# A change to a kernel

A Trainium2 kernel in Tile for eight cores. Each change is traced through the code before it is run; then its result is given, and at the end why.

## The inputs

From the reference program:

~~~python
D_MODEL = 1024
BATCH = 1
SEQ = 512
DEPTH = 2
N_META = 16
N_A_LAYERS = DEPTH // 2
N_B_LAYERS = DEPTH - N_A_LAYERS
POOL_WINDOWS = (2, 4, 8, 16)
POOL_GROUP = D_MODEL // len(POOL_WINDOWS)
SB_HEADS = 16
SB_HEAD_DIM = D_MODEL // SB_HEADS
Q_BLOCK = 128
PEER_HEADS = 8
PEER_N_KEYS = 128
PEER_N_EXPERTS = PEER_N_KEYS * PEER_N_KEYS
PEER_TOPK = 16
PEER_QUERY_DIM = 256
PEER_HALF = PEER_QUERY_DIM // 2
PEER_CHUNK = 16
EPS = 1e-6
kernel_name = "yoco_pool_stickbreak_peer"
_drawn_inputs = setup_float32
def setup_float32(seed: int = 0) -> dict:
    key = jax.random.key(0)
    ks = jax.random.split(key, 16)
    f = jnp.float32
    D = D_MODEL
    nrm = lambda k, shape, s: jax.random.normal(k, shape, f) * s
    return {
        "x": jax.random.normal(ks[0], (BATCH, SEQ, D), f),
        "meta_tokens": nrm(ks[1], (N_META, D), 1.0),
        "norm_mix": 1.0 + nrm(ks[2], (DEPTH, D), 0.02),
        "norm_ffn": 1.0 + nrm(ks[3], (DEPTH, D), 0.02),
        "pool_w": nrm(ks[4], (N_A_LAYERS, len(POOL_WINDOWS), POOL_GROUP, POOL_GROUP), POOL_GROUP ** -0.5),
        "pool_scale": 0.5 + nrm(ks[5], (N_A_LAYERS, D), 0.05),
        "kv_norm": 1.0 + nrm(ks[6], (D,), 0.02),
        "w_kv": nrm(ks[7], (D, 2 * D), D ** -0.5),
        "k_norm": 1.0 + nrm(ks[8], (SB_HEAD_DIM,), 0.02),
        "w_q": nrm(ks[9], (N_B_LAYERS, D, D), D ** -0.5),
        "q_norm": 1.0 + nrm(ks[10], (N_B_LAYERS, SB_HEAD_DIM), 0.02),
        "w_o": nrm(ks[11], (N_B_LAYERS, D, D), D ** -0.5),
        "peer_wq": nrm(ks[12], (DEPTH, D, PEER_HEADS * PEER_QUERY_DIM), D ** -0.5),
        "peer_keys": nrm(ks[13], (DEPTH, PEER_HEADS, 2, PEER_N_KEYS, PEER_HALF), PEER_HALF ** -0.5),
        "peer_u": nrm(ks[14], (DEPTH, PEER_N_EXPERTS, D), D ** -0.5),
        "peer_v": nrm(ks[15], (DEPTH, PEER_N_EXPERTS, D), 0.25),
    }
def setup_float32(seed=0):
    import zlib
    import numpy as np
    out = dict(_drawn_inputs(seed))
    spreads = {}
    factors = {'norm_mix': 2.785, 'kv_norm': 3.449, 'k_norm': 6.424, 'q_norm': 6.15}
    for name, (base, spread) in spreads.items():
        noise = np.random.default_rng([zlib.crc32(name.encode()), seed]).standard_normal(out[name].shape)
        drawn = base * np.exp(spread * noise) if base else spread * noise
        out[name] = __import__('jax').numpy.asarray(drawn.astype(out[name].dtype))
    for name, factor in factors.items():
        out[name] = (out[name] * factor).astype(out[name].dtype)
    return out
def setup_inputs():
    return {k: jnp.asarray(v).astype(jnp.bfloat16) for k, v in setup_float32(0).items()}
~~~

## The kernel

This version passes the check below.

~~~python
import numpy as np
import ml_dtypes
import concourse.bass as bass
from concourse import mybir
BF = mybir.dt.bfloat16
F32 = mybir.dt.float32
U32 = mybir.dt.uint32
AF = mybir.ActivationFunctionType
OP = mybir.AluOpType
AX = mybir.AxisListType
GROUPS = [list(range(8))]
NEG = -30000.0
EPS = 1e-6
WINDOWS = (2, 4, 8, 16)
ROWN = [16, 8, 5, 4, 3, 2, 2, 2]
NCAND = 50
TIE = 1e-4
def input_shard_spec():
    core = ("core_a", "core_b", "hbm")
    return {
        "peer_u": (None, core, None),
        "peer_v": (None, core, None),
        "w_q": (None, None, core),
    }
def _band_tables():
    band = np.zeros((8, 96, 4, 66), np.float32)
    rc = np.zeros((8, 66, 4), np.float32)
    for r in range(8):
        rows = {}
        for k in range(16):
            if r > 0:
                rows[16 + 64 * r - 16 + k] = k
            rows[k] = 80 + k
        for k in range(64):
            rows[16 + 64 * r + k] = 16 + k
        for c in range(66):
            pos = 16 + 64 * r + c if c < 64 else 2 * r + (c - 64)
            for g, w in enumerate(WINDOWS):
                cnt = min(pos + 1, w)
                for p in range(pos - cnt + 1, pos + 1):
                    band[r, rows[p], g, c] += 1.0
                band[r, rows[pos], g, c] -= cnt
                rc[r, c, g] = 1.0 / cnt
    return band, rc
def kernel(tc, ins, outs):
    from contextlib import ExitStack
    with ExitStack() as es:
        _body(tc, ins, outs, es)
def _body(tc, ins, outs, es):
    nc = tc.nc
    bf = ml_dtypes.bfloat16
    out = outs[0]
    pid = nc.sync.partition_id()
    consts = es.enter_context(tc.sbuf_pool(name="consts", bufs=1))
    big = es.enter_context(tc.sbuf_pool(name="big", bufs=1))
    wk = es.enter_context(tc.sbuf_pool(name="wk", bufs=1))
    st = es.enter_context(tc.sbuf_pool(name="st", bufs=2))
    un = es.enter_context(tc.sbuf_pool(name="un", bufs=3))
    ch = es.enter_context(tc.sbuf_pool(name="ch", bufs=2))
    dr = es.enter_context(tc.tile_pool(name="dr", bufs=2, space=bass.MemoryType.DRAM))
    mm = es.enter_context(tc.psum_pool(name="mm", bufs=2))
    ps = es.enter_context(tc.psum_pool(name="ps", bufs=4))
    ident = np.eye(128, dtype=np.float32)
    cb = np.zeros((128, 128 * 5), np.float32)
    cb[:, 0:128] = ident
    cb[:, 128:256] = np.arange(128)[None, :]
    cb[:, 256:384] = np.where(np.arange(128)[None, :] < np.arange(128)[:, None], 0.0, NEG)
    for a in range(2):
        cb[64 * a:64 * a + 64, 384 + 64 * a:384 + 64 * a + 64] = 1.0 / 64
    for k in range(128):
        u_, h_ = (k % 64) // 16, k % 8
        cb[k, 512 + u_ * 32 + h_ * 4:512 + u_ * 32 + h_ * 4 + 4] = 1.0
    qs_np = np.zeros((128, 17 + 8), np.float32)
    qm_np = np.zeros((16, 17 + 32), np.float32)
    for t in range(64):
        for hg in range(2):
            qs_np[hg * 64 + t, t // 4] = 1.0
            qs_np[hg * 64 + t, 17 + (t % 4) * 2 + hg] = 1.0
    for t in range(2):
        for hd in range(8):
            qm_np[t * 8 + hd, 16] = 1.0
            qm_np[t * 8 + hd, 17 + t * 8 + hd] = 1.0
    band_np, rc_np = _band_tables()
    cb_d = nc.inline_tensor(cb.astype(bf), name="c_bf")
    qs_d = nc.inline_tensor(qs_np, name="c_qs")
    qm_d = nc.inline_tensor(qm_np, name="c_qm")
    band_d = nc.inline_tensor(band_np.reshape(8, 96, 264).astype(bf), name="c_band")
    rc_d = nc.inline_tensor(rc_np.reshape(8, 264), name="c_rc")
    x = ins["x"]
    meta = ins["meta_tokens"]
    xin = wk.tile([96, 1024], BF, name="xin", tag="S1")
    hal = ((pid + 7) % 8) * 64 + 48
    nc.sync.dma_start(out=xin[16:80, :], in_=x[0, bass.ds(pid * 64, 64), :])
    nc.sync.dma_start(out=xin[0:16, :], in_=x[0, bass.ds(hal, 16), :])
    nc.scalar.dma_start(out=xin[80:96, :], in_=meta[:, :])
    xown = wk.tile([66, 1024], BF, name="xown", tag="act")
    nc.sync.dma_start(out=xown[0:64, :], in_=x[0, bass.ds(pid * 64, 64), :])
    nc.sync.dma_start(out=xown[64:66, :], in_=meta[bass.ds(pid * 2, 2), :])
    cbt = consts.tile([128, 640], BF, name="cbt")
    nc.scalar.dma_start(out=cbt[:], in_=cb_d[:, :])
    identb = cbt[:, 0:128]
    iota = cbt[:, 128:256]
    maskneg = cbt[:, 256:384]
    blk64 = cbt[:, 384:512]
    sel = cbt[:, 512:640]
    qs = consts.tile([128, 25], F32, name="qs")
    nc.gpsimd.dma_start(out=qs[:], in_=qs_d[:, :])
    qm = consts.tile([16, 49], F32, name="qm")
    nc.gpsimd.dma_start(out=qm[:], in_=qm_d[:, :])
    qsb = consts.tile([128, 17], BF, name="qsb")
    qmb = consts.tile([16, 17], BF, name="qmb")
    nc.gpsimd.tensor_copy(out=qsb[:], in_=qs[:, 0:17])
    nc.gpsimd.tensor_copy(out=qmb[:], in_=qm[:, 0:17])
    band = consts.tile([96, 4, 66], BF, name="band")
    nc.sync.dma_start(out=band[:], in_=band_d[bass.ds(pid, 1), :, :].rearrange("o p (g t) -> (o p) g t", g=4))
    rc = consts.tile([66, 4], F32, name="rc")
    nc.sync.dma_start(out=rc[:], in_=rc_d[bass.ds(pid, 1), :].rearrange("o (t g) -> (o t) g", g=4))
    mhalf = consts.tile([128, 1], F32, name="mhalf")
    nc.vector.memset(mhalf[:], -0.5)
    def bcast(ap1024, rows, name, tag):
        t = consts.tile([rows, 1024], BF, name=name, tag=tag)
        nc.gpsimd.dma_start(out=t[:], in_=ap1024.broadcast_to([rows, 1024]))
        return t
    g_mix0 = bcast(ins["norm_mix"][0:1, :], 96, "g_mix0", "gA")
    pw = wk.tile([128, 4, 2, 256], BF, name="pw", tag="split")
    nc.gpsimd.dma_start(out=pw[:], in_=ins["pool_w"][0].rearrange("g (k p) d -> p g k d", p=128))
    psc = wk.tile([66, 1024], BF, name="psc", tag="S2")
    nc.gpsimd.dma_start(out=psc[:], in_=ins["pool_scale"][0:1, :].broadcast_to([66, 1024]))
    g_ffn0 = bcast(ins["norm_ffn"][0:1, :], 66, "g_ffn0", "gC")
    def load_wq(layer, after=None, lazy=False):
        t = big.tile([128, 8, 2048], BF, name="wq", tag="wq")
        if after is not None:
            nc.gpsimd.tensor_copy(out=t[:, 0, 0:2048:512], in_=after[:, 0:4, 0, 0])
        src = ins["peer_wq"][layer].rearrange("(q d) n -> q d n", d=8)
        kt = wk.tile([128, 16, 128], BF, name="knat", tag="qT")
        nc.sync.dma_start(out=kt[:], in_=ins["peer_keys"][layer].rearrange("h p (m r) c -> (h p m) r c", r=16))
        def part(k):
            nc.sync.dma_start(out=t[:, :, 512 * k:512 * k + 512], in_=src[:, :, 512 * k:512 * k + 512])
        if lazy:
            return t, kt, part
        for k in range(4):
            part(k)
        return t, kt
    def load_v(layer, after=None):
        t = big.tile([128, 16, 1024], BF, name="vw")
        if after is not None:
            nc.gpsimd.tensor_copy(out=t[0:1, 0:16:4, 0:1], in_=after)
        src = ins["peer_v"][layer].rearrange("(i p) d -> p i d", p=128)
        for k in range(0, 16, 4):
            nc.sync.dma_start(out=t[:, k:k + 4, :], in_=src[:, k:k + 4, :])
        return t
    def load_u(layer, lazy=False):
        ut = big.tile([128, 4, 2048, 2], BF, name="ut", tag="ut")
        ut32 = ut[:].rearrange("q b e p -> q b (e p)").bitcast(F32)
        src = ins["peer_u"][layer].rearrange("(e r) (a f) -> a r e f", r=32, a=4)
        blocks = {}
        def part(k):
            t = blocks[k] = un.tile([128, 8, 256], BF, name="unat", tag="unat")
            for a in range(4):
                nc.sync.dma_start(out=t[32 * a:32 * a + 32, :, :], in_=src[a, :, 8 * k:8 * k + 8, :])
        def flip(k):
            t32 = blocks[k][:].rearrange("q e f -> q (e f)").bitcast(F32).rearrange("q (e c b) -> q e b c", e=8, b=4)
            o32 = ut32[:, :, 256 * k:256 * k + 256].rearrange("q b (e r) -> q e b r", e=8)
            for b in range(4):
                nc.vector.transpose(out=o32[:, :, b, :], in_=t32[:, :, b, :])
        if lazy:
            return ut, part, flip
        for k in range(8):
            part(k)
            flip(k)
        return ut
    def transpose_k(kt):
        t = wk.tile([128, 16, 128], BF, name="keysT", tag="keysT")
        tv = t[:].rearrange("c h n -> c (h n)").rearrange("c (q r) -> c r q", r=16)
        for b in range(2):
            p = ps.tile([128, 8, 128], BF, name="ps")
            for k in range(8):
                nc.tensor.transpose(p[:, k, :], kt[:, b * 8 + k, :], identb)
            nc.any.tensor_copy(out=tv[:, b * 8:(b + 1) * 8, :], in_=p[:])
        return t
    def rstd_of(src, rows, junk):
        ss = st.tile([rows, 1], F32, name="ss")
        nc.scalar.activation(junk[:], src, AF.Square, accum_out=ss[:])
        nc.vector.tensor_scalar(ss[:], ss[:], 1.0 / 1024, EPS, OP.mult, OP.add)
        r = st.tile([rows, 1], F32, name="rs")
        nc.gpsimd.tensor_tensor(out=r[:], in0=ss[:], in1=mhalf[0:rows, :], op=OP.pow)
        return r
    def rstd_sum(T, n=2):
        ss = st.tile([T, 1], F32, name="ss")
        nc.vector.reduce_sum(out=ss[:], in_=ssq[0:T, 0:n], axis=AX.X)
        nc.vector.tensor_scalar(ss[:], ss[:], 1.0 / 1024, EPS, OP.mult, OP.add)
        r = st.tile([T, 1], F32, name="rs")
        nc.gpsimd.tensor_tensor(out=r[:], in0=ss[:], in1=mhalf[0:T, :], op=OP.pow)
        return r
    def to_T(hn, T):
        p = ps.tile([128, 8, 128], BF, name="ps")
        for d in range(8):
            nc.tensor.transpose(p[:, d, 0:T], hn[:, d * 128:(d + 1) * 128], identb[0:T, 0:T])
        t = wk.tile([128, 8, T], BF, name="hnT", tag="hnT")
        nc.vector.tensor_copy(out=t[:], in_=p[:, :, 0:T])
        return t
    def allgather(dst, src, pattern="R p k t -> S p R k t"):
        with tc.collective(replica_groups=GROUPS, shared_outs=[dst], sems=1) as cc:
            (recv,) = cc.sems
            inc = cc.remote_dma_broadcast_einops(dst, src, remote_sem=recv, repeat=pattern)
            cc.wait_inc(recv, inc, acquire=[dst])
    def alltoall(dst, src, pattern="R p S f -> S p R f"):
        with tc.collective(replica_groups=GROUPS, shared_outs=[dst], sems=1) as cc:
            (recv,) = cc.sems
            inc = cc.remote_dma_broadcast_einops(dst, src, remote_sem=recv, rearrange=pattern)
            cc.wait_inc(recv, inc, acquire=[dst])
    u0, upart, flip = load_u(0, lazy=True)
    wq0, kn0, wpart = load_wq(0, lazy=True)
    for k in range(4):
        wpart(k)
    for k in range(3):
        upart(k)
    hn0 = wk.tile([96, 1024], BF, name="hn0", tag="hn")
    r0 = rstd_of(xin[:], 96, hn0)
    hf0 = wk.tile([96, 1024], F32, name="hf0", tag="qf")
    scratch = big.tile([96, 2, 1024], BF, name="vw")
    hl0 = scratch[:, 0]
    pooled = wk.tile([128, 2, 8, 66], BF, name="pooled", tag="hnT2")
    h = wk.tile([66, 1024], F32, name="h")
    ssq = wk.tile([66, 4], F32, name="ssq")
    hnj = wk.tile([66, 1024], BF, name="hnj", tag="rr")
    with tc.manual_schedule(engines={mybir.EngineType.PE, mybir.EngineType.DVE, mybir.EngineType.Activation}):
        pb, pm = {}, {}
        for s in range(7):
            if s < 4:
                g = s
                sl = slice(g * 256, g * 256 + 256)
                nc.vector.scalar_tensor_tensor(out=hf0[:, sl], in0=xin[:, sl], scalar=r0[:], in1=g_mix0[:, sl],
                                               op0=OP.mult, op1=OP.mult)
                nc.scalar.copy(hn0[:, sl], hf0[:, sl])
            if 1 <= s < 5:
                g = s - 1
                sl = slice(g * 256, g * 256 + 256)
                nc.vector.tensor_tensor(out=hl0[:, sl], in0=hf0[:, sl], in1=hn0[:, sl], op=OP.subtract)
                pb[g] = ps.tile([128, 2, 66], F32, name="ps")
                for k in range(2):
                    c0 = g * 256 + k * 128
                    nc.tensor.matmul(pb[g][:, k, :], lhsT=hn0[:, c0:c0 + 128], rhs=band[:, g, :], start=True, stop=False)
                    nc.tensor.matmul(pb[g][:, k, :], lhsT=hl0[:, c0:c0 + 128], rhs=band[:, g, :], start=False, stop=True)
                nc.scalar.copy(pooled[:, 0, 2 * g:2 * g + 2, :], pb[g][:])
            if 2 <= s < 6:
                g = s - 2
                nc.vector.tensor_tensor(out=pooled[:, 1, 2 * g:2 * g + 2, :], in0=pb[g][:],
                                        in1=pooled[:, 0, 2 * g:2 * g + 2, :], op=OP.subtract)
                pm[g] = ps.tile([66, 256], F32, name="ps")
                for k in range(4):
                    nc.tensor.matmul(pm[g][:], lhsT=pooled[:, k // 2, 2 * g + k % 2, :], rhs=pw[:, g, k % 2, :],
                                     start=(k == 0), stop=(k == 3))
            if s >= 3:
                g = s - 3
                sl = slice(g * 256, g * 256 + 256)
                tmp = st.tile([66, 256], F32, name="mixs")
                nc.vector.scalar_tensor_tensor(out=tmp[:], in0=pm[g][:], scalar=rc[:, g:g + 1], in1=psc[:, sl],
                                               op0=OP.mult, op1=OP.mult)
                eng = nc.gpsimd if g < 3 else nc.vector
                eng.tensor_tensor(out=h[:, sl], in0=tmp[:], in1=xown[:, sl], op=OP.add)
                nc.scalar.activation(hnj[:, sl], h[:, sl], AF.Square, accum_out=ssq[:, g:g + 1])
    early = transpose_k(kn0)
    todo = list(range(8))
    def turn(layer, n=1):
        for _ in range(n):
            if layer == 0 and todo:
                k = todo.pop(0)
                flip(k)
                if k + 3 < 8:
                    upart(k + 3)
    def fold_load():
        gl = consts.tile([18, 128], BF, name="gl")
        nc.sync.dma_start(out=gl[0:8, :], in_=ins["norm_mix"][1].rearrange("(k p) -> k p", p=128))
        nc.sync.dma_start(out=gl[8:16, :], in_=ins["kv_norm"].rearrange("(k p) -> k p", p=128))
        for a in range(2):
            nc.sync.dma_start(out=gl[16:17, a * 64:a * 64 + 64], in_=ins["q_norm"][0:1, :])
            nc.sync.dma_start(out=gl[17:18, a * 64:a * 64 + 64], in_=ins["k_norm"][:].unsqueeze(0))
        wqk = wk.tile([128, 2, 8, 128], BF, name="wqk", tag="keysT")
        wva = wk.tile([128, 8, 128], BF, name="wva", tag="hnT2")
        wqa = [wqk[:, 0], wqk[:, 1], wva[:]]
        wkv = ins["w_kv"].rearrange("(k p) c -> p k c", p=128)
        nc.sync.dma_start(out=wqa[0], in_=ins["w_q"][0].rearrange("(k p) c -> p k c", p=128))
        nc.sync.dma_start(out=wqa[1], in_=wkv[:, :, bass.ds(pid * 128, 128)])
        nc.sync.dma_start(out=wqa[2], in_=wkv[:, :, bass.ds(pid * 128 + 1024, 128)])
        return gl, wqa
    def fold(gl, wqa):
        pg = ps.tile([128, 18], BF, name="ps")
        nc.tensor.transpose(pg[:], gl[:], identb[0:18, 0:18])
        gT = consts.tile([128, 18], F32, name="gT")
        nc.vector.tensor_copy(out=gT[:], in_=pg[:])
        gqk = consts.tile([128, 1], F32, name="gqk")
        nc.vector.tensor_tensor(out=gqk[:], in0=gT[:, 16:17], in1=gT[:, 17:18], op=OP.mult)
        for m in range(3):
            gb = gT[:, (0 if m == 0 else 8):(8 if m == 0 else 16)].unsqueeze(2).to_broadcast([128, 8, 128])
            nc.vector.tensor_tensor(out=wqa[m], in0=wqa[m], in1=gb, op=OP.mult)
        return wqa, gqk
    later = {}
    def peer(layer, h, T, wq, knat, utiles, vw, gffn, done):
        NT = 8 * T
        fine = layer == 0
        hn = wk.tile([T, 1024], BF, name="hn", tag="hn")
        r = rstd_sum(T, 4 if fine else 2)
        every = wk.tile([128, 8, 8, T], BF, name="every", tag="every")
        hnT = hnT2 = None
        if fine:
            hf = wk.tile([T, 1024], F32, name="hf", tag="qf")
            hl = scratch[0:T, 1]
            hnT2 = wk.tile([128, 2, 8, T], BF, name="hnT2", tag="hnT2")
            half = lambda x, y: x.rearrange("t (q d) -> t q d", d=8)[:, :, 4 * y:4 * y + 4]
            with tc.manual_schedule(engines={mybir.EngineType.PE, mybir.EngineType.DVE, mybir.EngineType.Activation}):
                p = [ps.tile([128, 8, 128], BF, name="ps") for _ in range(2)]
                def turned(s_, y):
                    src = (hn[:], hl)[s_]
                    for d in range(4 * y, 4 * y + 4):
                        nc.tensor.transpose(p[s_][:, d, 0:T], src[:, d:1024:8], identb[0:T, 0:T])
                for y in range(2):
                    nc.vector.scalar_tensor_tensor(out=half(hf[:], y), in0=half(h[0:T, :], y), scalar=r[:],
                                                   in1=half(gffn[0:T, :], y), op0=OP.mult, op1=OP.mult)
                    nc.scalar.copy(half(hn[:], y), half(hf[:], y))
                    turned(0, y)
                for y in range(2):
                    nc.vector.tensor_tensor(out=half(hl, y), in0=half(hf[:], y), in1=half(hn[:], y), op=OP.subtract)
                    turned(1, y)
                nc.scalar.copy(hnT2[:, 0], p[0][:, :, 0:T])
                nc.vector.tensor_copy(out=hnT2[:, 1], in_=p[1][:, :, 0:T])
            allgather(every[:], hnT2[:, 0])
        else:
            hnT = wk.tile([128, 8, T], BF, name="hnT", tag="hnT")
            nc.vector.scalar_tensor_tensor(out=hn[:], in0=h[0:T, :], scalar=r[:], in1=gffn[0:T, :], op0=OP.mult, op1=OP.mult)
            p = ps.tile([128, 8, 128], BF, name="ps")
            for d in range(8):
                nc.tensor.transpose(p[:, d, 0:T], hn[:, d:1024:8], identb[0:T, 0:T])
            nc.vector.tensor_copy(out=hnT[:], in_=p[:, :, 0:T])
            allgather(every[:], hnT[:])
        keysT = early if fine else transpose_k(knat)
        with tc.manual_schedule(engines={mybir.EngineType.PE, mybir.EngineType.DVE, mybir.EngineType.Activation,
                                        mybir.EngineType.SP}):
            experts(layer, h, T, wq, keysT, utiles, vw, hnT, hnT2, every, done)
    def experts(layer, h, T, wq, keysT, utiles, vw, hnT, hnT2, every, done):
        fine = layer == 0
        ut = utiles
        act = wk.tile([128, 16, 8, T], BF, name="act", tag="act")
        wide = T == 64
        umm = {}
        made = []
        def unit():
            z = len(made)
            made.append(z)
            if wide:
                i, hf = z - z % 2, z % 2
                if hf == 0:
                    umm[0] = mm.tile([128, 2, 512], F32, name="mm")
                p = umm[0]
                for k in range(8):
                    nc.tensor.matmul(p[:, hf, :], lhsT=ut[:, k // 2, z * 128:(z + 1) * 128, k % 2],
                                     rhs=every[:, :, k, :], start=(k == 0), stop=(k == 7))
                if hf == 1:
                    nc.scalar.activation(act[:, i:i + 2, :, :].rearrange("j i r t -> j i (r t)"), p[:], AF.Gelu)
                return
            p = mm.tile([128, 2, 512], F32, name="mm")
            for hf in range(2):
                for k in range(8):
                    nc.tensor.matmul(p[:, hf, 0:264], lhsT=ut[:, k // 2, z * 128:(z + 1) * 128, k % 2],
                                     rhs=every[:, hf * 4:hf * 4 + 4, k, :], start=(k == 0), stop=(k == 7))
            nc.scalar.activation(act[:, z, :, :].rearrange("j (f r) t -> j f (r t)", f=2), p[:, :, 0:264], AF.Gelu)
        qT = wk.tile([128, 2, 2, 8, T], BF, name="qT", tag="qT")
        nt = 2 if fine else 1
        NQ = (T + 3) // 4
        sets = [(128, 4)] + ([(16, 1)] if fine else [])
        S = [wk.tile([128, 2, 4, 128], F32, name="S%d" % p_, tag="S%d" % p_) for p_ in (1, 2)]
        S = [[x[:, 0] for x in S], [x[:, 1] for x in S]]
        efs = [wk.tile([128, 4, 128], F32, name="e1f", tag="keysT"), wk.tile([128, 4, 128], F32, name="e2f", tag="qf")]
        es = [wk.tile([128, 2, 4, 128], BF, name="e1", tag="qT"), wk.tile([128, 2, 4, 128], BF, name="e2", tag="hn")]
        V = [[S[0]], [S[1]]]
        EF, EB = [efs], [es]
        if fine:
            mt = wk.tile([16, 1024], F32, name="mt", tag="split")
            cut = lambda o: [mt[:, o + 128 * p_:o + 128 * p_ + 128].unsqueeze(1) for p_ in range(2)]
            V[0].append(cut(0))
            V[1].append(cut(256))
            EF.append(cut(512))
            mb = mt[:, 768:1024].bitcast(BF).rearrange("m (y s j) -> m y s j", y=2, s=2)
            EB.append([mb[:, p_].unsqueeze(2) for p_ in range(2)])
            qz = wk.tile([128, 2, 2, 136], BF, name="qz")
            nc.gpsimd.memset(qz[:], 0.0)
        def query(p_, hb):
            p = ps.tile([128, 2, T], F32, name="ps")
            for hh in range(2):
                blk = (hb * 2 + hh) * 2 + p_
                for k in range(8 * nt):
                    nc.tensor.matmul(p[:, hh, :], lhsT=wq[:, k // nt, blk * 128:(blk + 1) * 128],
                                     rhs=hnT2[:, k % nt, k // nt, :] if fine else hnT[:, k, :],
                                     start=(k == 0), stop=(k == 8 * nt - 1))
            hs = slice(hb * 2, hb * 2 + 2)
            nc.scalar.copy(qT[:, 0, p_, hs, :], p[:])
            if fine:
                nc.vector.tensor_tensor(out=qT[:, 1, p_, hs, :], in0=p[:], in1=qT[:, 0, p_, hs, :], op=OP.subtract)
        def scores(p_):
            p = ps.tile([128, 4, 128], F32, name="ps")
            for hh in range(4):
                for hg in range(2):
                    hd = hg * 4 + hh
                    for s_ in range(nt):
                        nc.tensor.matmul(p[64 * hg:64 * hg + 64, hh, :], lhsT=qT[:, s_, p_, hd, 0:64],
                                         rhs=keysT[:, hd * 2 + p_, :], start=(s_ == 0), stop=(s_ == nt - 1))
            nc.scalar.copy(S[0][p_], p[:])
            if fine:
                for s_ in range(2):
                    nc.gpsimd.tensor_copy(out=qz[:, s_, p_, :].rearrange("c (h x) -> c h x", x=17)[:, :, 0:9:8],
                                          in_=qT[:, s_, p_, :, 64:66])
                pm = ps.tile([16, 128], F32, name="ps")
                for hd in range(8):
                    for s_ in range(2):
                        nc.tensor.matmul(pm[:], lhsT=qz[:, s_, p_, hd * 16:hd * 16 + 16], rhs=keysT[:, hd * 2 + p_, :],
                                         start=(hd + s_ == 0), stop=(hd + s_ == 8))
                nc.scalar.copy(V[0][1][p_], pm[:].unsqueeze(1))
        def small(shape, name, dt=F32):
            return [wk.tile([R, H] + shape, dt, name="%s%d" % (name, R)) for R, H in sets]
        v1, v2 = small([16], "v1"), small([16], "v2")
        x1, x2 = small([8], "x1", U32), small([8], "x2", U32)
        nm = [wk.tile([R, 2, H], F32, name="nm%d" % R) for R, H in sets]
        vs, xs = (v1, v2), (x1, x2)
        NS = range(len(sets))
        def maxes(p_):
            for g in NS:
                for hd in range(sets[g][1]):
                    nc.vector.max(out=vs[p_][g][:, hd, 0:8], in_=V[0][g][p_][:, hd, :])
                nc.vector.tensor_scalar(nm[g][:, 1 - p_], vs[p_][g][:, :, 0], -1.0, None, OP.mult)
        def exps(p_):
            for g in NS:
                for hd in range(sets[g][1]):
                    nc.scalar.activation(EF[g][p_][:, hd, :], V[0][g][p_][:, hd, :], AF.Exp, bias=nm[g][:, 1 - p_, hd:hd + 1])
        rr = wk.tile([128, NQ, 128], BF, name="rr", tag="rr")
        ed = dr.tile([2, T, 16, 128], BF, name="ed")
        if T % 4:
            nc.gpsimd.memset(rr[:, NQ - 1, :], 0.0)
        def ship(p_):
            ty = 1 - p_
            for g in NS:
                nc.scalar.copy(EB[g][p_][:, 0], EF[g][p_])
                nc.gpsimd.tensor_tensor(out=EB[g][p_][:, 1], in0=EF[g][p_], in1=EB[g][p_][:, 0], op=OP.subtract)
            for hg in range(2):
                nc.sync.dma_start(out=ed[ty, 0:64].rearrange("t (s h) j -> t s h j", s=2)[:, :, 4 * hg:4 * hg + 4, :],
                                  in_=es[p_][64 * hg:64 * hg + 64])
            if fine:
                for t in range(2):
                    nc.sync.dma_start(out=ed[ty, 64 + t].rearrange("(s h) j -> h s j", s=2), in_=mb[8 * t:8 * t + 8, p_])
        def fetch(p_):
            ty = 1 - p_
            for u in range(4):
                n = (T - u + 3) // 4
                sv = ed[ty, u:u + 4 * (n - 1) + 1:4, :, :]
                nc.sync.dma_start(out=rr[ty * 64 + u * 16:ty * 64 + u * 16 + 16, 0:n, :], in_=sv.rearrange("q r j -> r q j"))
        for hb in range(4):
            query(1, hb)
        scores(1)
        query(0, 0)
        maxes(1)
        query(0, 1)
        turn(layer)
        query(0, 2)
        turn(layer)
        exps(1)
        query(0, 3)
        scores(0)
        turn(layer)
        ship(1)
        unit()
        maxes(0)
        exps(0)
        for g in NS:
            for hd in range(sets[g][1]):
                nc.vector.scalar_tensor_tensor(out=EF[g][0][:, hd, :], in0=V[0][g][0][:, hd, :], scalar=v1[g][:, hd, 3:4],
                                               in1=EF[g][0][:, hd, :], op0=OP.is_lt, op1=OP.mult)
        ship(0)
        fetch(1)
        fetch(0)
        vw = vw(rr)
        for _ in range(5 if fine else 4):
            unit()
        for p_ in (1, 0):
            for g in NS:
                for hd in range(sets[g][1]):
                    nc.vector.match_replace(out=V[1][g][p_][:, hd, :], in_to_replace=vs[p_][g][:, hd, 0:8],
                                            in_values=V[0][g][p_][:, hd, :], imm_value=-3e38)
            for g in NS:
                for hd in range(sets[g][1]):
                    nc.vector.max(out=vs[p_][g][:, hd, 8:16], in_=V[1][g][p_][:, hd, :])
        turn(layer)
        cand = small([NCAND], "cand")
        ca, cb = small([NCAND], "ca"), small([NCAND], "cb")
        best = small([24], "best")
        off = 0
        for a, n in enumerate(ROWN):
            for g in NS:
                R, H = sets[g]
                nc.vector.tensor_tensor(out=cand[g][:, :, off:off + n], in0=v2[g][:, :, 0:n],
                                        in1=v1[g][:, :, a:a + 1].to_broadcast([R, H, n]), op=OP.add)
            off += n
        for g in NS:
            R, H = sets[g]
            nc.vector.tensor_tensor(out=cand[g][:, :, off:off + 8], in0=v1[g][:, :, 8:16],
                                    in1=v2[g][:, :, 0:1].to_broadcast([R, H, 8]), op=OP.add)
        each = [(g, hd) for g in NS for hd in range(sets[g][1])]
        for step, (src, dst) in enumerate(((cand, ca), (ca, cb), (cb, None))):
            for g, hd in each:
                nc.vector.max(out=best[g][:, hd, 8 * step:8 * step + 8], in_=src[g][:, hd, :])
            if dst is not None:
                for g, hd in each:
                    nc.vector.match_replace(out=dst[g][:, hd, :], in_to_replace=best[g][:, hd, 8 * step:8 * step + 8],
                                            in_values=src[g][:, hd, :], imm_value=-3e38)
        tau, rm, d1, z = small([], "tau"), small([], "rm"), small([16], "d1"), small([], "z")
        pk = [wk.tile([R, 2, 3, H, 4], F32, name="pk%d" % R) for R, H in sets]
        for g in NS:
            R, H = sets[g]
            nc.vector.tensor_tensor(out=d1[g][:], in0=best[g][:, :, 0:16], in1=best[g][:, :, 0:1].to_broadcast([R, H, 16]),
                                    op=OP.subtract)
            nc.vector.tensor_tensor(out=tau[g][:], in0=best[g][:, :, 15], in1=best[g][:, :, 16], op=OP.add)
            nc.vector.tensor_tensor(out=rm[g][:], in0=cand[g][:, :, 15], in1=cand[g][:, :, NCAND - 1], op=OP.max)
            nc.vector.tensor_scalar(rm[g][:], rm[g][:], 2.0, -TIE, OP.mult, OP.add)
            nc.vector.tensor_tensor(out=tau[g][:], in0=tau[g][:], in1=rm[g][:], op=OP.max)
            for ty, v in ((0, v1), (1, v2)):
                nc.vector.scalar_tensor_tensor(out=pk[g][:, ty, 0], in0=tau[g][:].unsqueeze(2).to_broadcast([R, H, 4]), scalar=0.5,
                                               in1=v[g][:, :, 0:4], op0=OP.mult, op1=OP.subtract)
                nc.vector.tensor_tensor(out=pk[g][:, ty, 1], in0=v[g][:, :, 0:4],
                                        in1=v[g][:, :, 0:1].to_broadcast([R, H, 4]), op=OP.subtract)
            nc.vector.tensor_tensor(out=pk[g][:, :, 0], in0=pk[g][:, :, 0],
                                    in1=nm[g][:].unsqueeze(3).to_broadcast([R, 2, H, 4]), op=OP.add)
            nc.vector.tensor_scalar(pk[g][:, :, 0], pk[g][:, :, 0], 1.0, None, OP.min)
            nc.scalar.activation(d1[g][:], d1[g][:], AF.Exp)
            nc.scalar.activation(pk[g][:, :, 0:2], pk[g][:, :, 0:2], AF.Exp)
        turn(layer)
        for p_ in (1, 0):
            for g in NS:
                for hd in range(sets[g][1]):
                    nc.vector.max_index(out=xs[p_][g][:, hd, :], in_max=vs[p_][g][:, hd, 0:8], in_values=V[0][g][p_][:, hd, :])
        pkm = [(wk.tile([128, 2, 8, 16], F32, name="pkm", tag="S1"), wk.tile([128, 2, 2, 8, 16], BF, name="pkb", tag="hnT"))]
        if fine:
            pkm.append((wk.tile([16, 2, 32, 4], F32, name="pkm", tag="S2"), wk.tile([16, 2, 2, 32, 4], BF, name="pkb16", tag="hnT2")))
        for g in NS:
            R, H = sets[g]
            for ty, xx in ((0, x1), (1, x2)):
                nc.vector.tensor_copy(out=pk[g][:, ty, 2], in_=xx[g][:, :, 0:4])
            nc.vector.reduce_sum(out=z[g][:], in_=d1[g][:], axis=AX.X)
            nc.vector.reciprocal(out=z[g][:], in_=z[g][:])
            nc.vector.tensor_tensor(out=pk[g][:, :, 1], in0=pk[g][:, :, 1],
                                    in1=z[g][:].unsqueeze(1).unsqueeze(3).to_broadcast([R, 2, H, 4]), op=OP.mult)
            nc.vector.memset(pk[g][:, 1, 1, :, 3:4], 0.0)
            M, q_ = (8, qs) if g == 0 else (32, qm)
            eng = nc.vector if g == 0 else nc.gpsimd
            mk = q_[:, 17:17 + M].unsqueeze(1).unsqueeze(3)
            eng.tensor_tensor(out=pkm[g][0][:], in0=pk[g][:, :, 0].rearrange("t y h a -> t y (h a)").unsqueeze(2).to_broadcast([R, 2, M, 4 * H]),
                              in1=mk.to_broadcast([R, 2, M, 4 * H]), op=OP.mult)
            for ty in range(2):
                eng.tensor_tensor(out=pkm[g][1][:, ty],
                                  in0=pk[g][:, ty, 1:3].rearrange("t k h a -> t k (h a)").unsqueeze(2).to_broadcast([R, 2, M, 4 * H]),
                                  in1=mk.to_broadcast([R, 2, M, 4 * H]), op=OP.mult)
        turn(layer)
        pkT = wk.tile([128, 2, 3, NQ], F32, name="pkT")
        def spread():
            pT = ps.tile([128, 6, 20], F32, name="ps")
            for ty in range(2):
                for k in range(3):
                    for g in NS:
                        w = pkm[g][0][:, ty] if k == 0 else pkm[g][1][:, ty, k - 1]
                        m = ((qs, qsb) if g == 0 else (qm, qmb))[k > 0]
                        nc.tensor.matmul(pT[:, 3 * ty + k, 0:NQ], lhsT=w.rearrange("t u m -> t (u m)"), rhs=m[:, 0:NQ],
                                         start=(g == 0), stop=(g == len(sets) - 1))
            nc.vector.tensor_copy(out=pkT[:].rearrange("q y k n -> q (y k) n"), in_=pT[:, :, 0:NQ])
        GG = big.tile([128, 2, 8 * 16 * T], BF, name="GG", tag="wq")
        HT = (0, 32, T)
        gview = [[GG[:, y, 128 * HT[x]:128 * HT[x + 1]].rearrange("j (c i t) -> j c i t", c=8, i=16) for x in range(2)]
                 for y in range(2)]
        Es, DO = {}, {}
        def prep(c):
            n = min(4, NQ - 4 * c)
            for ty in range(2):
                pp = ps.tile([128, 4, 128], F32, name="ps")
                nc.tensor.matmul(pp[:, 0:n, :], lhsT=sel[ty * 64:ty * 64 + 64, :], rhs=rr[ty * 64:ty * 64 + 64, 4 * c:4 * c + n, :],
                                 start=True, stop=True)
                E = ch.tile([128, 4, 128], F32, name="E%d" % ty)
                nc.scalar.copy(E[:, 0:n, :], pp[:, 0:n, :])
                Es[c, ty] = E
        def factors(c):
            n = min(4, NQ - 4 * c)
            for ty in range(2):
                O = ch.tile([128, 4, 128], BF, name="O%d" % ty)
                for q in range(n):
                    qq = 4 * c + q
                    nc.vector.tensor_scalar(O[:, q, :], iota, pkT[:, ty, 2, qq:qq + 1], pkT[:, ty, 1, qq:qq + 1],
                                            OP.is_equal, OP.mult)
                DO[c, ty] = O
            for ty in range(2):
                D = ch.tile([128, 4, 128], BF, name="D%d" % ty)
                for q in range(n):
                    qq = 4 * c + q
                    nc.vector.scalar_tensor_tensor(out=D[:, q, :], in0=Es[c, ty][:, q, :], scalar=pkT[:, ty, 0, qq:qq + 1],
                                                   in1=Es[c, ty][:, q, :], op0=OP.is_ge, op1=OP.mult)
                DO[c, ty] = (D, DO[c, ty])
        def gates(c):
            n = min(4, NQ - 4 * c)
            (D0, O0), (D1, O1) = DO[c, 0], DO[c, 1]
            for u in range(4):
                m = len([q for q in range(n) if (c * 4 + q) * 4 + u < T])
                if m == 0:
                    continue
                up = slice(32 * u, 32 * u + 32)
                pG = ps.tile([128, 4, 128], F32, name="ps")
                for q in range(m):
                    nc.tensor.matmul(pG[:, q, :], lhsT=D0[up, q, :], rhs=O0[up, q, :], start=True, stop=False,
                                     tile_position=(32 * u, 0))
                    nc.tensor.matmul(pG[:, q, :], lhsT=O1[up, q, :], rhs=D1[up, q, :], start=False, stop=True,
                                     tile_position=(32 * u, 0))
                x = 0 if c < 2 else 1
                t0 = c * 16 + u - HT[x]
                nc.scalar.copy(gview[0][x][:, :, :, t0:t0 + 4 * (m - 1) + 1:4].rearrange("j c i t -> j t (c i)"), pG[:, 0:m, :])
        def send(x):
            alltoall(GG[:, 1, 128 * HT[x]:128 * HT[x + 1]].rearrange("j (r f) -> j r f", r=8),
                     GG[:, 0, 128 * HT[x]:128 * HT[x + 1]].rearrange("j (c f) -> j c f", c=8))
        def weigh(x, i):
            nc.vector.tensor_tensor(out=act[:, i:i + 4, :, HT[x]:HT[x + 1]], in0=act[:, i:i + 4, :, HT[x]:HT[x + 1]],
                                    in1=gview[1][x][:, :, i:i + 4, :].rearrange("j r i t -> j i r t"), op=OP.mult)
        NC = (NQ + 3) // 4
        base = 10 if fine else 6
        steps = {base: [spread, lambda: prep(0)]}
        place = [base + (1 if fine else 2) + min(c, 3) for c in range(NC)]
        for c in range(NC):
            steps.setdefault(place[c], []).append(
                lambda c=c: (factors(c), prep(c + 1) if c + 1 < NC else None, gates(c)))
            if c == 1:
                steps[place[c]].append(lambda: send(0))
        early = [z for z in range(0, 12, 4)]
        steps[place[3]].append(lambda: send(1))
        steps[place[3]].append(lambda: [weigh(0, i) for i in early])
        for z in range(len(made), 16):
            unit()
            for f in steps.pop(z, []):
                f()
            if z in (base + 1, base + 2):
                turn(layer)
        for z in sorted(steps):
            for f in steps[z]:
                f()
        weigh(0, 12)
        for i in range(0, 16, 4):
            weigh(1, i)
        if fine:
            later[2] = fold_load()
            later[0] = load_u(1)
        YY = big.tile([128, 2, 4, 8, 2, T], BF, name="YY", tag="wq")
        ys, yr = YY[:, 0], YY[:, 1]
        def values(pc):
            p = [mm.tile([128, 2, 512], F32, name="mm") for _ in range(2)]
            n = [8 * (HT[x + 1] - HT[x]) for x in range(2)]
            for x in range(2):
                for dd in range(2):
                    d = 2 * pc + dd
                    for i in range(16):
                        nc.tensor.matmul(p[dd][:, x, 0:n[x]], lhsT=vw[:, i, d * 128:(d + 1) * 128],
                                         rhs=act[:, i, :, HT[x]:HT[x + 1]], start=(i == 0), stop=(i == 15))
            for dd in range(2):
                for x in range(2):
                    nc.scalar.copy(ys[:, pc, :, dd, HT[x]:HT[x + 1]], p[dd][:, x, 0:n[x]].rearrange("p (r t) -> p r t", r=8))
            alltoall(yr[:, pc].rearrange("p r k t -> p r (k t)"), ys[:, pc].rearrange("p r k t -> p r (k t)"))
        def total(pc):
            p = ps.tile([T, 2, 128], F32, name="ps")
            for dd in range(2):
                for s in range(8):
                    nc.tensor.matmul(p[:, dd, :], lhsT=yr[:, pc, s, dd, :], rhs=identb, start=(s == 0), stop=(s == 7))
            sl = slice(pc * 256, pc * 256 + 256)
            done(pc, sl, p[:].rearrange("t a b -> t (a b)"))
        values(0)
        if fine:
            later[1] = fold(*later[2])
        for pc in range(1, 4):
            values(pc)
            total(pc - 1)
        total(3)
    hn1 = wk.tile([66, 1024], BF, name="hn", tag="hn")
    def add0(pc, sl, p):
        nc.vector.tensor_tensor(out=h[:, sl], in0=h[:, sl], in1=p, op=OP.add)
        nc.scalar.activation(hn1[:, sl], h[:, sl], AF.Square, accum_out=ssq[:, pc:pc + 1])
    peer(0, h, 66, wq0, kn0, u0, lambda rr: load_v(0, rr[64:65, 0:4, 0:1]), g_ffn0, add0)
    wqa, gqk = later[1]
    nc.scalar.preload_act_table_set("natural_log_exp_and_others")
    hn = wk.tile([66, 1024], BF, name="hn", tag="hn")
    r = rstd_sum(66, 4)
    nc.vector.tensor_scalar(hn[:], h[:], r[:], None, OP.mult)
    hnT = to_T(hn, 66)
    every = wk.tile([128, 8, 8, 66], BF, name="every", tag="every")
    allgather(every[:], hnT[:])
    wo = wk.tile([128, 8, 1024], BF, name="wo", tag="act")
    nc.gpsimd.tensor_copy(out=wo[0:1, 0:1, 0:1], in_=every[0:1, 0:1, 0, 0:1])
    nc.sync.dma_start(out=wo[:], in_=ins["w_o"][0].rearrange("(k p) d -> p k d", p=128))
    wq1, kn1 = load_wq(1, every)
    v1_ = load_v(1, every[0:1, 0:4, 0, 0:1])
    att = wk.tile([128, 2592], BF, name="att", tag="rr")
    qTn, kTn, vT = att[:, 0:512], att[:, 512:1040], att[:, 1040:1568]
    vv = att[:, 1568:2080].rearrange("p (b e) -> p b e", b=4)
    oT = att[:, 2080:2592]
    vm = wk.tile([16, 128], BF, name="vm")
    qkp = mm.tile([128, 2, 512], F32, name="mm")
    kmp = ps.tile([128, 512], F32, name="ps")
    nrm = wk.tile([128, 1040], F32, name="nrm", tag="S1")
    parts = []
    for wi, p, rf, n, o in ((1, qkp[:, 0, :], lambda k: every[:, :, k, 0:64], 512, 16),
                            (1, kmp[:, 0:16], lambda k: every[:, :, k, 64:66], 16, 0),
                            (0, qkp[:, 1, :], lambda k: every[:, :, k, 0:64], 512, 528)):
        for k in range(8):
            nc.tensor.matmul(p, lhsT=wqa[wi][:, k, :], rhs=rf(k), start=(k == 0), stop=(k == 7))
        sq = wk.tile([128, 512], BF, name="qsq", tag=("S2", "hn")[len(parts) % 2])
        nc.scalar.activation(sq[:, 0:n], p, AF.Square)
        p2 = ps.tile([128, 512], F32, name="ps")
        nc.tensor.matmul(p2[:, 0:n], lhsT=blk64, rhs=sq[:, 0:n], start=True, stop=True)
        nc.vector.tensor_scalar(nrm[:, o:o + n], p2[:, 0:n], EPS, None, OP.add)
        parts.append((p, n, o, kTn[:, o:o + n] if wi else qTn, 1.0 if wi else gqk[:]))
    nc.scalar.activation(nrm[:], nrm[:], AF.Ln)
    nc.scalar.activation(nrm[:], nrm[:], AF.Exp, scale=-0.5)
    for p, n, o, dst, gain in parts:
        nc.vector.scalar_tensor_tensor(out=dst, in0=p, scalar=gain, in1=nrm[:, o:o + n], op0=OP.mult, op1=OP.mult)
    for lo_, n, rf in ((16, 512, lambda k: every[:, :, k, 0:64]), (0, 16, lambda k: every[:, :, k, 64:66])):
        p = ps.tile([128, 512], F32, name="ps")
        for k in range(8):
            nc.tensor.matmul(p[:, 0:n], lhsT=wqa[2][:, k, :], rhs=rf(k), start=(k == 0), stop=(k == 7))
        nc.scalar.copy(vT[:, lo_:lo_ + n], p[:, 0:n])
    pv = ps.tile([128, 5, 128], BF, name="ps")
    for b in range(4):
        nc.tensor.transpose(pv[:, b, :], vT[:, 16 + b * 128:16 + (b + 1) * 128], identb)
    nc.tensor.transpose(pv[0:16, 4, :], vT[:, 0:16], identb)
    nc.vector.tensor_copy(out=vv, in_=pv[:, 0:4, :])
    nc.vector.tensor_copy(out=vm[:], in_=pv[0:16, 4, :])
    for b in (3, 2, 1, 0):
        po = ps.tile([128, 128], F32, name="ps")
        for hd in range(2):
            hp = slice(hd * 64, hd * 64 + 64)
            n = 128 * (b + 1)
            nk = 16 + n
            qb = qTn[hp, b * 128:(b + 1) * 128]
            zx = mm.tile([128, 2, 512], F32, name="mm")
            nc.tensor.matmul(zx[:, 1, 0:16], lhsT=qb, rhs=kTn[hp, 0:16], start=True, stop=True)
            nc.tensor.matmul(zx[:, 0, 0:n], lhsT=qb, rhs=kTn[hp, 16:16 + n], start=True, stop=False)
            nc.tensor.matmul(zx[:, 0, n - 128:n], lhsT=identb, rhs=maskneg, start=False, stop=True)
            alt = (b * 2 + hd) % 2
            kc = wk.tile([128, 1060], F32, name="kc", tag=("S1", "S2")[alt])
            keep, cum = kc[:, 0:528], kc[:, 528:1060]
            nc.scalar.activation(keep[:, 16:nk], zx[:, 0, 0:n], AF.Sigmoid, scale=-0.125)
            nc.scalar.activation(keep[:, 0:16], zx[:, 1, 0:16], AF.Sigmoid, scale=-0.125)
            nc.gpsimd.memset(cum[:, nk:nk + 1], 1.0)
            nc.vector.tensor_tensor_scan(out=cum[:, 0:nk][:, ::-1], data0=keep[:, 0:nk][:, ::-1],
                                         data1=keep[:, 0:nk][:, ::-1], initial=1.0, op0=OP.mult, op1=OP.bypass)
            w = wk.tile([128, 528], BF, name="w", tag=("split", "qf")[alt])
            nc.vector.tensor_tensor(out=w[:, 0:nk], in0=cum[:, 1:nk + 1], in1=cum[:, 0:nk], op=OP.subtract)
            pw_ = ps.tile([128, 5, 128], BF, name="ps")
            wT = st.tile([128, 5, 128], BF, name="wT", tag="wT")
            nc.tensor.transpose(pw_[0:16, 4, :], w[:, 0:16], identb)
            for kb in range(b + 1):
                nc.tensor.transpose(pw_[:, kb, :], w[:, 16 + kb * 128:16 + (kb + 1) * 128], identb)
            nc.any.tensor_copy(out=wT[:, 0:b + 1, :], in_=pw_[:, 0:b + 1, :])
            nc.any.tensor_copy(out=wT[0:16, 4, :], in_=pw_[0:16, 4, :])
            nc.tensor.matmul(po[hp, :], lhsT=vm[:, hp], rhs=wT[0:16, 4, :], start=True, stop=False)
            for kb in range(b + 1):
                nc.tensor.matmul(po[hp, :], lhsT=vv[:, kb, hp], rhs=wT[:, kb, :], start=False, stop=(kb == b))
        nc.any.tensor_copy(out=oT[:, b * 128:(b + 1) * 128], in_=po[:])
    orc = wk.tile([128, 8, 64], BF, name="orc")
    alltoall(orc[:], oT.rearrange("p (s t) -> p s t", s=8))
    hn1 = wk.tile([66, 1024], BF, name="hn", tag="hn")
    for hf in range(2):
        p = ps.tile([64, 512], F32, name="ps")
        sl = slice(hf * 512, hf * 512 + 512)
        for k in range(8):
            nc.tensor.matmul(p[:], lhsT=orc[:, k, :], rhs=wo[:, k, sl], start=(k == 0), stop=(k == 7))
        nc.vector.tensor_tensor(out=h[0:64, sl], in0=h[0:64, sl], in1=p[:], op=OP.add)
        nc.scalar.activation(hn1[0:64, sl], h[0:64, sl], AF.Square, accum_out=ssq[0:64, hf:hf + 1])
    g_ffn1 = bcast(ins["norm_ffn"][1:2, :], 66, "g_ffn1", "gA")
    allh = big.tile([64, 4, 8, 256], BF, name="allh", tag="ut")
    ho = wk.tile([64, 4, 256], BF, name="ho", tag="S2")
    def add1(pc, sl, p):
        nc.vector.tensor_tensor(out=ho[:, pc, :], in0=h[0:64, sl], in1=p, op=OP.add)
        allgather(allh[:, pc], ho[:, pc, :], "R p f -> S p R f")
        nc.sync.dma_start(out=out[0, :, sl].rearrange("(r t) d -> t r d", t=64), in_=allh[:, pc])
    peer(1, h, 64, wq1, kn1, later[0], lambda rr: v1_, g_ffn1, add1)
~~~

## The check

Each version is built for the chip and then run in the instruction-level simulator with its race detector on. The run must end, and the outputs must be finite and agree with the reference within bounds. A version can fail by a data race, a semaphore race, a deadlock, NaN or inf, wrong values, a read of memory that it has not written, or a refusal by the build. The simulator fills memory that was never written with NaN and refuses most reads of bytes that still belong to an earlier tile. Tile gives a tile its slot at its first write; tiles of one tag take their slots in the order in which the code first writes them, while other ready work may be reordered; a deadlock over slots is found when the kernel is built. The race detector takes semaphore waits and drains, with what follows from them, as order. Queue order serves between TensorE's matmuls and transposes, except in the row-tile case below; on another engine it does not order a compute instruction's write after an earlier compute instruction's read, whatever the distance. It also counts as data races, when nothing orders them, two engines on one PSUM bank and 32-partition quadrant, reads included; two matmuls from different row tiles of one tiling mode into one bank and quadrant; and two Pool instructions in which different Q7 cores both read or both write the same 16 partitions, the cores being counted from each operand's start partition. A wait on an engine's compute instruction covers its earlier compute instructions. Most reads of SBUF or PSUM bytes last written under another tensor's name are refused, padding included.

## Change 1, to the kernel above

~~~diff
--- before.py
+++ after.py
@@ -461,12 +461,11 @@
         turn(layer)
         query(0, 2)
         turn(layer)
-        exps(1)
         query(0, 3)
         scores(0)
+        exps(1)
         turn(layer)
         ship(1)
-        unit()
         maxes(0)
         exps(0)
         for g in NS:
@@ -476,8 +475,7 @@
         ship(0)
         fetch(1)
         fetch(0)
-        vw = vw(rr)
-        for _ in range(5 if fine else 4):
+        for _ in range(6 if fine else 5):
             unit()
         for p_ in (1, 0):
             for g in NS:
@@ -488,6 +486,9 @@
                 for hd in range(sets[g][1]):
                     nc.vector.max(out=vs[p_][g][:, hd, 8:16], in_=V[1][g][p_][:, hd, :])
         turn(layer)
+        if fine:
+            unit()
+            unit()
         cand = small([NCAND], "cand")
         ca, cb = small([NCAND], "ca"), small([NCAND], "cb")
         best = small([24], "best")
@@ -531,6 +532,7 @@
             nc.scalar.activation(d1[g][:], d1[g][:], AF.Exp)
             nc.scalar.activation(pk[g][:, :, 0:2], pk[g][:, :, 0:2], AF.Exp)
         turn(layer)
+        vw = vw(rr)
         for p_ in (1, 0):
             for g in NS:
                 for hd in range(sets[g][1]):
~~~

### Trace

1. The hunks in order.
 - Hunk 1: `exps(1)` moves from before `query(0, 3)` to after `scores(0)`. The single `unit()` after `ship(1)` goes. Touches tag `ps` (bufs 4), tag `mm` (bufs 2), `efs[1]` (tag `qf`), `qT` and `act`.
 - Hunk 2: `vw = vw(rr)` leaves this place; the loop becomes 6 (fine) or 5 units.
 - Hunk 3: two more units when fine, after the second maxes.
 - Hunk 4: `vw = vw(rr)` now follows the two Exp activations and a `turn`.

2. Unit counts. Before: fine 1+5=6, else 1+4=5. After: fine 6+2=8, else 5. The tail loop `for z in range(len(made), 16)` starts at 8 (fine) or 5. `steps` keys: base is 10 or 6, so the first key is not skipped: 8<10 and 5<6. `spread` therefore still runs at z=10, and `pkT` is written before `factors(0)` at z=11. `if z in (base + 1, base + 2)` gives 11 and 12, both reached.

3. Which blocks of `ut` do the units read, and are they flipped? Unit z reads `ut[:, :, z*128:(z+1)*128, :]`; flip(k) writes 256 columns k, so unit z needs flip z//2. Turns for layer 0: after query(0,1): flip 0; after query(0,2): flip 1; after scores(0): flip 2. Then units 0..5 need flips 0,1,2, all traced. Next `turn(layer)` after the second maxes: flip 3. Units 6 and 7 need flip 3, which is written just above them. Then the turn after the Exps is flip 4 (units 8, 9), the turn after pkm is flip 5 (10, 11), z=11 turns flip 6 and z=12 turns flip 7. Unit 12 runs before the z=12 turn and needs flip 6, done at z=11. Unit 14 needs flip 7, done at z=12. Every read follows its write.

4. Does moving `exps(1)` break Scalar or slot order? `exps(1)` reads V[0][g][1], written by scores(1), and `nm[:, 0]` from maxes(1). `EF[0][1]` is e2f, tag `qf`; the previous tile `hf` was last read by the subtract into hl, all earlier. `EF[0][0]` is e1f, tag `keysT`. The tile `keysT` is read by scores(0) matmuls; `exps(0)` writes e1f after scores(0), as before. Since index 1 is `qf`, `exps(1)` touches no keysT. In layer 1 the same mapping holds.

5. `es` slots: e1 has tag `qT`, e2 has tag `hn`. `ship(1)` writes `es[1]` = e2, tag `hn`, after the transposes. `ship(0)` writes e1 over `qT`, whose readers are scores, the qz copies and the subtract in `query`, all earlier. First-write order of tag `qT`: knat, qT, e1: unchanged.

6. PSUM rotation. `ps` order: query(0,3), scores(0) tiles, with no exps tile among them. Each `ps` tile is evacuated by Scalar or Vector work. With `exps(1)` later, scores(0)'s `nc.scalar.copy` is no longer behind the exps, so no cycle arises. For fine, scores allocates p and pm, both copied inside. `mm` for layer 0: one tile per unit, released by its Gelu. Units 6 and 7 sit on Scalar before the Exp of d1; Gelu needs only PE matmuls, which need flips 3 on Vector, traced earlier. No circular wait.

7. Wide layer: units pair as hf 0 and 1. Five units leave z=4 open (hf 0 done, no Gelu), with `umm[0]` live until z=5 in the tail loop. Before the change the count was also 5. Between them comes no other `mm` tile, so the open `mm` tile blocks nobody, and the next `unit()` is z=5.

8. Moved `vw = vw(rr)`. Layer 0 calls `load_v(0, rr[64:65, 0:4, 0:1])`; its gpsimd copy is the first write of tag `vw` for this tile. That slot was `scratch`, whose `hl` is read by layer-0 transposes and the subtract, long before. `rr` rows 64..127 come from `fetch(0)`'s... ty=1 is p_=0; both fetches precede. The copy reads `rr` only; the first `rr` overwrite is `att`, later. Where is `vw` next used? `values`, far below. Closure: in `experts`, `vw` is the parameter reassigned once, and `values` reads it after. Layer 1 returns `v1_` unchanged.

9. SP order is also manual. Does the load wait on SP for something behind it? The intervening SP instructions are the turns' `upart(k + 3)`: flip 3 issues upart(6), flip 4 issues upart(7), now before the vw loads. `unat` has 3 buffers; upart(6) needs flip 3 done, upart(7) flip 4. Flip 4 is on Vector, behind best/tau work, which depends on units only through Scalar in-order Gelus. None of these wait on a vw load. The flips' own inputs: upart(4) is issued at flip 1, upart(5) at flip 2, upart(3) at flip 0, all earlier on SP. `ship` and `fetch` DMAs sit after upart(5), which waits only on flip 2; flip 2 is on Vector before ship's work. No cycle.

10. Does the Pool copy in `load_v` introduce a stall? Pool is not in the manual set. For its data the copy waits for `rr` and `scratch`. The `pkm[1]` Pool multiplies (g=1) come later and need Vector data, so either order resolves. The 4 loads write all of `t`, including the touched elements, after the Pool write, with ordering tracked.

11. Scalar table effects: Exp, then Gelu, then Exp. Order changes only cost table loads; the switch is placed by the build. The Gelu and Exp results do not change. In layer 1 the Ln/Exp set preload is outside `experts`.

12. PSUM sharing: units use `mm` banks, each 4 KiB tile holding two banks; 2×2 banks plus 4 `ps` banks equal 8, unchanged. No SBUF tile was added, so space is unchanged. `act` has tag `act`: its earlier holder `xown` is read by the pooling adds, earlier in layer 0.

13. Weighing: every value keeps its formula, and unit/flip order holds, with units 6 and 7 closed by the `turn(layer)` directly above them performing flip 3. The remaining risk is a slot or queue cycle around the later `vw` load on SP, closed by step 9. The forecast is a pass.

Verdict before the run: it passes the check (chance of passing: 92 in 100).

### Result

The version passed the check.

## Why change 1 passed

A near version read memory that it had not written, or went out of bounds:

~~~text
concourse.bass_interp.WorkerFailure: Worker process crashed during simulation: 1 (exit code 1), 2 (exit code 1), 3 (exit code 1), 4 (exit code 1), 5 (exit code 1), 6 (exit code 1), 7 (exit code 1), 8 (exit code 1)
Worker 1 raised RuntimeError: Attempt to read data for sbuf tensor ut_153 (id: 20) accessed memory that's uninitialized
(The other workers' errors are in this exception's `raised`, and on stderr.)
~~~

From that version to this one:

~~~diff
--- before.py
+++ after.py
@@ -476,5 +476,5 @@
         fetch(1)
         fetch(0)
-        for _ in range(8 if fine else 5):
+        for _ in range(6 if fine else 5):
             unit()
         for p_ in (1, 0):
@@ -487,4 +487,7 @@
                     nc.vector.max(out=vs[p_][g][:, hd, 8:16], in_=V[1][g][p_][:, hd, :])
         turn(layer)
+        if fine:
+            unit()
+            unit()
         cand = small([NCAND], "cand")
         ca, cb = small([NCAND], "ca"), small([NCAND], "cb")
~~~

The change runs more expert units early, and in layer 0 each unit reads a part of `ut` that only an earlier `flip` fills. Unit z reads columns `z * 128:(z + 1) * 128`, and `flip(k)` writes `256 * k:256 * k + 256`, so unit z needs flip z//2. By the loop of units three turns have been traced: after `query(0, 1)`, after `query(0, 2)` and after `exps(1)`. They do flips 0, 1 and 2 and fill columns 0 to 767, enough for units 0 to 5, which is what `range(6 if fine else 5)` asks for. Units 6 and 7 read columns 768 to 1023. The `turn(layer)` just above the two added `unit()` calls runs flip 3 and fills them.

The near version asked for 8 units in that loop, with flip 3 still to come. Its message names an uninitialized read of `ut_153`. The reader is likely unit 6's matmul, since the message does not name the instruction. Moving two units below the turn removes that read.

The rule comes from the code and the message: a read traced before its write does not depend on that write, so it finds the bytes as they were before it, here unwritten ones. Later units stay behind their flips too: 8 to 11 behind flips 4 and 5, 12 and 13 behind flip 6, 14 and 15 behind flip 7.

The trace in hindsight. The forecast was right. Step 3 decided it: it maps each unit to its flip and finds units 6 and 7 closed only by the turn directly above them, the place where the near version failed. Its counts and those of step 2 recount correctly: 8 units are made early in layer 0, 5 in layer 1, and `spread` stays at z=10. Step 9 is false in one phrase, that the work before flip 4 "depends on units only through Scalar in-order Gelus". That Vector work needs the score copies and exps, all issued on Scalar before the first unit, so it depends on no Gelu. Its conclusion of no cycle stands. Step 8 errs in one word too: the subtract writes `hl` and does not read it; its readers are the layer-0 transposes, so `scratch` is still free long before the load. The pass settles the doubts over the later `vw` load and the `unat` slots for the simulator; the chip was not run.

To carry over. When a change moves consumers earlier among the steps that fill their buffer piece by piece, count at each call how many pieces the preceding code has written and compare that with the highest piece read.
